# A change to a kernel

A Trainium2 kernel in raw Bass. Each change is traced through the code before it is run; then its result is given, and at the end why.

## The inputs

From the reference program:

~~~python
D_MODEL = 1024
BATCH = 1
SEQ = 128
DEPTH = 2
DEC_BATCH = 1
DEC_SEQ = 512
PAST_LEN = 128
GRID_W = 64
POOL_WIDTH = 256
POOL_GROUPS = 4
POOL_GROUP_DIM = POOL_WIDTH // POOL_GROUPS
POOL_WINDOWS = (2, 4, 8, 16)
NA_HEADS = 8
NA_HEAD_DIM = 64
NA_WIDTH = NA_HEADS * NA_HEAD_DIM
NA_WIN_ROWS = 8
NA_WIN_COLS = 16
GLA_WIDTH = D_MODEL - POOL_WIDTH - NA_WIDTH
GLA_HEADS = 4
GLA_DV = GLA_WIDTH // GLA_HEADS
GLA_DK = GLA_DV // 2
GLA_KEY_WIDTH = GLA_HEADS * GLA_DK
GLA_GATE_RANK = 16
GLA_GATE_TAU = 16.0
GLA_CHUNK = 64
ROPE_THETA = 10000.0
D_FF = -(-8 * D_MODEL // (3 * 256)) * 256
NORM_EPS = 1e-6
IN_SIZES = (POOL_WIDTH, NA_WIDTH, NA_WIDTH, NA_WIDTH, GLA_KEY_WIDTH, GLA_KEY_WIDTH, GLA_WIDTH, GLA_WIDTH, GLA_GATE_RANK, GLA_GATE_RANK)
IN_WIDTH = sum(IN_SIZES)
IN_SPLIT_POINTS = tuple(int(s) for s in np.cumsum(IN_SIZES)[:-1])
kernel_name = 'hybrid_pool_natten_gla_diffusion_step'
~~~

The reference program's inputs, by name, type and shape:

~~~text
x_prompt: float32 [1, 128, 1024]
x_sample: float32 [1, 512, 1024]
c: float32 [1, 1024]
cache_na_k: float32 [1, 2, 8, 128, 64]
cache_na_v: float32 [1, 2, 8, 128, 64]
state_gla_fwd: float32 [1, 2, 4, 32, 64]
state_gla_bwd: float32 [1, 2, 4, 32, 64]
c_ctx: float32 [1024]
w_ada: float32 [2, 1024, 6144]
b_ada: float32 [2, 6144]
norm1_gain: float32 [2, 1024]
norm2_gain: float32 [2, 1024]
w_in: float32 [2, 1024, 2592]
w_pool: float32 [2, 4, 64, 64]
pool_scale: float32 [2, 256]
q_norm_gain: float32 [2, 64]
k_norm_gain: float32 [2, 64]
rel_bias: float32 [2, 8, 15, 31]
w_gate_f: float32 [2, 16, 128]
b_gate_f: float32 [2, 128]
w_gate_b: float32 [2, 16, 128]
b_gate_b: float32 [2, 128]
gla_norm_gain: float32 [2, 64]
w_out: float32 [2, 1024, 1024]
w_ffn_in: float32 [2, 1024, 5632]
w_ffn_out: float32 [2, 2816, 1024]
~~~

## The kernel

This version passes the check below. Parts that the changes do not touch are left out, as marked.

~~~python
import math
from contextlib import ExitStack
import concourse.bass as bass
from concourse import mybir
F32 = mybir.dt.float32
F32R = mybir.dt.float32r
ALU = mybir.AluOpType
ACT = mybir.ActivationFunctionType
P = 128
DEPTH = 2
D = 1024
KT = D // P
LAT, CTX = 512, 128
T = LAT + CTX
HALF = T // 2
TE = T + 2
GW, GR = 64, 8
# ... lines 18 to 24 stand in the diff
NP = T // P
LIMIT = 40.0
LARGEST = math.exp(LIMIT)
TAU = 16.0
T_LR, T_K, T_Q, T_V, T_V1A, T_V1B, T_PAIR = 0, 1, 2, 3, 4, 5, 6
T_POOL = T_PAIR + 3 * PAIRS
T_G = T_POOL + 2
T_OUT = T_G + 2
T_FF = T_OUT + KT
OUT_AT = [T_FF + 2 * PLAIN + KT * c for c in range(len(FF_CHUNKS))]
NT = OUT_AT[-1] + KT
WN = NT // 2
NPAR, NLATE = 3, 6
KK_SLOTS = 4
LRW = 32
NHID = sum(FF_CHUNKS)
NMOD = 48
SHIFT1, SCALE1, GATE1, SHIFT2, SCALE2, GATE2 = range(0, NMOD, KT)
ADA_SLOTS, GM_SLOTS, MOD_SLOTS = 10, 4, 3
NMADE = GATE2 - GATE1
MADE_PAIRS = (range(NMADE // 2), range(4, NMADE // 2))
PAIR_STEP = (2, 2, 3, 3, 4, 5, 5, 6, 7, 8, 9, 10)
TURN_STEP = (4, 7, 11)
EVACUATED = [T_LR, T_K, T_Q, T_V, T_V1B] + list(range(T_PAIR, T_OUT))
NEV = len(EVACUATED)
def made_pair(l, q):
    return sum(len(m) for m in MADE_PAIRS[:l]) + (q - MADE_PAIRS[l].start if l < DEPTH else 0)
def kts_of(t):
    if t in (T_V1A, T_V1B):
        return KT // 2
    for n, start in zip(FF_CHUNKS, OUT_AT):
        if start <= t < start + KT:
            return n
    return KT
HALF_K = KT // 2
BLOCK = HALF_K * P
CHUNK_UNITS = [n - (0 if c else PLAIN) for c, n in enumerate(FF_CHUNKS)]
FIRST_OF = [sum(CHUNK_UNITS[:c]) for c in range(len(FF_CHUNKS))]
NUNIT = sum(CHUNK_UNITS)
NBLOCK = 7 * NUNIT
ROUND = 4
COMBOS = ("b11", "t1", "b21", "t2", "b22", "t3", "t4")
COMBO_OF = {"A11": "b11", "S1": "t1", "A22": "t4", "S2": "t2", "A12": "b21", "S4": "b22", "S3": "t3"}
SUM_ORDER = ("S1", "S2", "S4", "S3")
def blocks_of(c):
    out, n = [], CHUNK_UNITS[c]
    for i in range(n):
        out += [(i, "A11"), (i, "S1")] + ([(i - 1, "A22")] if i else []) + [(i, k) for k in ("S2", "A12", "S4", "S3")]
    return out + [(n - 1, "A22")]
BLOCKS = [blocks_of(c) for c in range(len(FF_CHUNKS))]
def block_slot(c, b):
    last = len(BLOCKS[c]) - 1
    return {last - 2: 2, last - 1: 3, last: 2}.get(b, b % ROUND)
def slot_before(c, b):
    return max([a for a in range(b) if block_slot(c, a) == block_slot(c, b)], default=None)
def slot_last(c, p):
    return max(b for b in range(len(BLOCKS[c])) if block_slot(c, b) // 2 == p)
def blocks_done(l, c, b):
    return l * NBLOCK + 7 * FIRST_OF[c] + b + 1
def lows_made(l, c, i, kind):
    group = "A" if kind[0] == "A" else "S"
    mine = [b for b in BLOCKS[c] if b[1][0] == group]
    before_ = (3 if group == "A" else 4) * (l * NUNIT + FIRST_OF[c])
    return before_ + mine.index((i, kind)) + 1
def sums_made(l, c, i, kind):
    return 4 * (l * NUNIT + FIRST_OF[c] + i) + SUM_ORDER.index(kind) + 1
def hid_row(j):
    return j - max(sum(FF_CHUNKS[:c]) for c in range(len(FF_CHUNKS)) if sum(FF_CHUNKS[:c]) <= j)
def unit_pair(c, i):
    return (CHUNK_UNITS[c] - 1 - i) % 2
def pair_loads(l, c, i):
    seen = 0
    for l_ in range(DEPTH):
        for c_, n in enumerate(CHUNK_UNITS):
            for i_ in range(n):
# ... lines 100 to 106 stand in the diff
    def take(key, n):
        if n:
            at[key] = (len(rows), n)
            rows.extend(rest[:n])
            del rest[:n]
    for l in range(DEPTH):
        for c, n in enumerate(CHUNK_UNITS):
            if c == 0:
                for j in range(PLAIN):
                    take((l, "plain", j), 0)
# ... lines 117 to 123 stand in the diff
C_G1, C_G2, C_PS, C_QG, C_KG, C_BF, C_BB, C_LG = 0, 8, 16, 18, 19, 20, 21, 22
C_SEL = 23
NSMALL = 27
V_GROUPS = (0, 16, 8, 24, 40, 32, 48)
BLOCK_GROUPS = ((0, 1), (2, 3), (3, 4), (5, 6))
KEY_START = (0, 8, 24, 32)
BIAS_KIND = (0, 1, 1, 2)
HEAD_STEPS, TAIL_STEPS = 10, 14
GEMM_STEPS = HEAD_STEPS * PAIRS + TAIL_STEPS
FIRST_UNIT = 13
TURN, VALUES = 2, 4
STEPS = FIRST_UNIT + HEAD_STEPS * PAIRS + VALUES + 2
MMS = 6 * KT
NHALVED = T_OUT - T_PAIR
OUT_ORDER = (2, 3, 4, 0, 1, 6, 7, 5)
EARLY = 5 * 6
UNITS = 5
NU = PAIRS * UNITS
CTX_UNIT = 4
HEAD_PRODUCTS, TAIL_PRODUCTS = (16, 16, 16, 16, 16, 16, 12, 12, 12, 12), (12, 12, 12, 12, 16, 16, 16)
def product_at(step):
    n, at = divmod(min(step, HEAD_STEPS * PAIRS), HEAD_STEPS)
    tail = min(step - HEAD_STEPS * PAIRS, TAIL_STEPS)
    if tail <= 0:
        return n * 3 * MMS + sum(HEAD_PRODUCTS[:at])
    return (3 * PAIRS + tail // 7 * 2) * MMS + sum(TAIL_PRODUCTS[:tail % 7])
def parts_done(step):
    last = [product_at(step - 1), product_at(step)] if step else [0, 0]
    return [divmod(m, 2) for m in range(2 * NHALVED) if last[0] < (m + 1) * MMS // 2 <= last[1]]
def tiles_done(step):
    return [n for n, half in parts_done(step) if half]
def units_at(step, lag):
    n = step - FIRST_UNIT - lag
    return [divmod(n // 2, UNITS)] if n % 2 == 0 and 0 <= n // 2 < NU else []
def gla_scores_at(step):
    return [j for j in range(NP) if step == 2 + j]
def gla_outs_at(step):
    return [j for j in range(NP) if step == 3 + j]
EARLY_FILLS, LATE_FILLS = ("vtr",), ("qsum", "ksum", "gsum", "pool")
def x_fills_at(step):
    out = [("go", j) for j in gla_outs_at(step)]
    out += [("vtr", c, i) for c in range(PAIRS) for i in range(2) if step == 10 * c + 11 + 2 * i]
    out += [("gsum", i, h) for i in range(2) for h in range(2) if step == 10 * i + 11 + h]
    out += [("qsum", c, h) for c in range(PAIRS) for h in range(2) if step == 10 * c + 4 + 2 * h]
    out += [("ksum", c, h) for c in range(PAIRS) for h in range(2) if step == 10 * c + 8 + h]
    out += [("pool", i, h) for i in range(2) for h in range(2) if step == 47 + 3 * i + h]
    return out
FILLS = {
    "S": ["a1", "n1", "zf", "rk", "kdf", "va0", "ufa"] + [("sc", j) for j in range(NP)]
    + ["n2"],
    "P": ["a2", "n1", "zf", "rk", "kdp", "va0", "ufb", "g1_0", "g2_0", "g1_1", "g2_1", "g1_2", "g2_2", "n2"],
    "O": ["b1", "c1", "zb", "kdb", "rq", "va1", "uba"] + [("go", j) for j in range(NP)]
    + [("pv", c, u) for c in range(PAIRS) for u in range(UNITS)],
    "X": ["b2", "c2", "zb", "rq", "va1", "ubb"] + [f for g in range(STEPS) for f in x_fills_at(g)],
}
ROOTS = ["n1", ("q", 0), ("k", 0), ("g", 0), ("q", 1), ("k", 1), ("g", 1), ("q", 2), ("k", 2), ("q", 3), ("k", 3), "n2"]
NR = len(ROOTS)
ONCE = {"a1", "a2", "b1", "b2", "c1", "c2"} | {f"g{n}_{i}" for n in (1, 2) for i in range(MADE_PAIRS[1].start // 4)}
def before(bank, name, l):
    first = FILLS[bank]
    return first.index(name) if l == 0 else len(first) + [f for f in first if f not in ONCE].index(name)
def after(bank, name, l):
    return before(bank, name, l) + 1
def norms(l, name):
    return l * (NR - 2) + ROOTS.index(name) - 1
# ... lines 189 to 194 left out
def acc_uses(l, t):
    slot = acc_slot(t)
    uses = [u for u in range(NT) if u != T_V1A and acc_slot(u) == slot]
    return l * len(uses) + uses.index(t)
def halved(l, t):
    return l * NHALVED + t - T_PAIR
def evacs(l, t):
    return l * NEV + EVACUATED.index(t)
class Count:
    def __init__(self):
        self.n = 0
    def up(self):
        self.n += 1
        return self.n
def build(nc, a, out):
    ctx = ExitStack()
    with ctx:
        def sb(name, shape, dt=F32, stack=ctx):
            return stack.enter_context(nc.sbuf_tensor(name, shape, dt))
        def sem(name):
            return ctx.enter_context(nc.semaphore(name))
        x = sb("x", [P, KT, T])
        combo = {}
        with ExitStack() as first:
            for n in ("b22", "t3", "t4"):
                combo[n] = [sb(f"{n}_{part}", [P, HALF_K, HALF], F32R, first) for part in ("hi", "lo")]
            copy1, copy2 = sb("copy1", [P, HALF], F32, first), sb("copy2", [P, HALF], F32, first)
            copy5 = [sb(f"copy5_{i}", [P, HALF], F32, first) for i in range(2)]
        h_hi, h_lo = sb("h_hi", [P, KT, TE], F32R), sb("h_lo", [P, KT, TE], F32R)
        raw = [sb(f"w_raw{p}", [P, KT * P]) for p in range(2)]
        w_hi = [sb(f"w_hi{p}", [P, KT * P], F32R) for p in range(2)]
        w_lo = [sb(f"w_lo{p}", [P, KT * P], F32R) for p in range(2)]
        mats = sb("mats", [P, 4, P])
        ident, blocks, ones, swap = (mats[:, i, :] for i in range(4))
        rope = sb("rope", [P, 2, T])
        causal = sb("causal", [P, 512])
        heads4 = sb("heads4", [P, 4])
        edges = sb("edges", [P, 2, 2, 2, 8])
        inv_w = sb("inv_w", [P, 2])
        small_all = sb("small_all", [P, DEPTH, NSMALL])
        b_ada = sb("b_ada", [P, DEPTH * NMOD])
        mods = sb("mods", [P, DEPTH * NMOD, 2])
        rstd = sb("rstd", [P, T])
        shift_cols = sb("shift_cols", [P, 2, 2])
        cond_rows = sb("cond_rows", [P, 2, D])
        gain = sb("gain", [P, 2, KT, 2])
        state_in = sb("state_in", [P, DEPTH, 2, CHUNK])
        cond = sb("cond", [P, KT, 32])
        wgate = sb("wgate", [P, 2 * P])
        wpool = sb("wpool", [P, 2, P])
        PADT = T + 32
        LAT0, CTX0 = 8, LAT + 24
        tmp = sb("tmp", [P, 2, PADT])
        padded = sb("padded", [P, PADT])
        root = sb("root", [P, T])
        with ExitStack() as first:
            ada = [sb(f"w_ada{s}", [P, KT * P], F32, first) for s in range(ADA_SLOTS)]
        with ExitStack() as first:
            kq = sb("kq", [P, 2, T], F32, first)
            kr = sb("kr", [P, T], F32, first)
            qr = sb("qr", [P, T], F32, first)
            z = sb("z", [P, 2, T], F32, first)
            zl = sb("zl", [P, 2, T], F32, first)
            bcum = sb("bcum", [P, 2, T], F32, first)
            kdT = sb("kdT", [P, 2, NP, P], F32, first)
            kk = sb("kk", [P, 2, 2, 2, 4, CHUNK], F32, first)
        with ExitStack() as first:
            row_t, rows_n = [], []
            for i in range(2):
# ... lines 264 to 269 stand in the diff
            for n in ("b11", "t1", "t2", "b21"):
                combo[n] = [sb(f"{n}_{part}", [P, HALF_K, HALF], F32R, first) for part in ("hi", "lo")]
            raw2 = [sb(f"w_unit{i}", [P, KT * P], F32, first) for i in range(2)]
        qn, kn = sb("qn", [P, 2, T]), sb("kn", [P, 2, T])
        ev = sb("ev", [P, T])
        with ExitStack() as first:
            lrT = sb("lrT", [P, T], F32, first)
        means1 = sb("means1", [P, T])
        vT = sb("vT", [P, T])
        with ExitStack() as first:
            gm = [sb(f"w_gm{i}", [P, KT * P], F32, first) for i in range(GM_SLOTS - 1)]
        bias = sb("bias", [P, 2, 3, 384])
        ctx_k, ctx_v = sb("ctx_k", [P, PAIRS, P]), sb("ctx_v", [P, 512])
        gla_o = sb("gla_o", [P, 2, T])
        row_stat = sb("row_stat", [P, 3, 4])
        decay = sb("decay", [P, 2, NCH])
        refs = sb("refs", [P, 2, T // SUB])
        final = sb("final", [P, 2, CHUNK])
        with ExitStack() as first:
            q_heads = [sb(f"q_heads{i}", [P, 2, 4, P], F32, first) for i in range(2)]
        gate = sb("gate", [P, 2, T])
        v_tok1 = sb("v_tok1", [P, 8, P])
        with ExitStack() as first:
            gm.append(sb("w_gm3", [P, KT * P], F32, first))
        v_tok = [sb("v_tok0", [P, 8, P]), v_tok1]
        with ExitStack() as first:
            neg_s = sb("neg_s", [P, 2, 384], F32, first)
            prob = sb("prob", [P, 2, 384], F32, first)
            probT = sb("probT", [P, 2, 384], F32, first)
        v_la = sb("v_la", [P, NP, 256])
        states = sb("states", [P, 2, NCH, CHUNK])
        att = sb("att", [P, 2, 4, P])
        acc = [ctx.enter_context(nc.psum_tensor(f"acc{p}", [P, 2, 512], F32)) for p in range(2)]
        bank = {n: ctx.enter_context(nc.psum_tensor(f"bank_{n}", [P, 512], F32)) for n in "SP"}
        pair = ctx.enter_context(nc.psum_tensor("banks_OX", [P, 2, 512], F32))
        bank |= {n: pair[:, i, :] for i, n in enumerate("OX")}
        head_s, head_p = (bank["S"], acc[1][:, 0, :]), (bank["P"], acc[1][:, 1, :])
        products = pair[:].rearrange("p b n -> p (b n)")
        S, PT, O, X = (bank[n] for n in "SPOX")
        par_in, late_in, cond_in, cond_made, layer_in = (
            sem(n) for n in ("par_in", "late_in", "cond_in", "cond_made", "layer_in"))
        x_in = [sem(f"x_in{i}") for i in range(KT // 2)]
        gm_in, gm_used = [sem(f"gm_in{i}") for i in range(GM_SLOTS)], sem("gm_used")
        ada_in = [sem(f"ada_in{s}") for s in range(ADA_SLOTS)]
        ada_used, shift_made = sem("ada_used"), sem("shift_made")
        lr_in, lr_done = sem("lr_in"), sem("lr_done")
        rows_in, rows_made, mod_used, mod_in = sem("rows_in"), sem("rows_made"), sem("mod_used"), [sem(f"mod_in{p}") for p in range(MOD_SLOTS)]
        raw_in, hi_made, lo_made, tile_done, acc_free, k_out = (
            [sem(f"{n}{p}") for p in range(2)]
            for n in ("raw_in", "hi_made", "lo_made", "tile_done", "acc_free", "k_out"))
        bias_in = [sem(f"bias_in{k}") for k in range(3)]
        half_done, half_free = sem("half_done"), sem("half_free")
        full = {n: sem(f"full_{n}") for n in "SPOX"}
        free = {n: sem(f"free_{n}") for n in "SPOX"}
        pt_full, pt_free = sem("pt_full"), sem("pt_free")
        sq_made, sq_added, sum_zeroed = sem("sq_made"), sem("sq_added"), sem("sum_zeroed")
        gla_sq, root_made, norm_done = sem("gla_sq"), sem("root_made"), sem("norm_done")
        gains_made, h_hi_made, h_made = sem("gains_made"), sem("h_hi_made"), sem("h_made")
        row_made, silu_made, hid_made = sem("row_made"), sem("silu_made"), sem("hid_made")
        log_made, args_made, rope_made, exps_made = (sem(n) for n in ("log_made", "args_made", "rope_made", "exps_made"))
        kd_made, qi_made, qe_made = sem("kd_made"), sem("qi_made"), sem("qe_made")
# ... lines 331 to 388 left out
        def _(sp):
# ... lines 390 to 407 left out
            for l in range(DEPTH):
# ... lines 409 to 465 left out
                def load_unit(c, i):
                    if i >= CHUNK_UNITS[c]:
# ... lines 468 to 475 left out
                    elif c:
                        last = CHUNK_UNITS[c - 1] - 1
# ... lines 478 to 484 left out
                for t in range(T_OUT, T_FF + 2 * PLAIN):
# ... lines 486 to 490 left out
                for c, start in enumerate(OUT_AT):
                    n = CHUNK_UNITS[c]
                    pair_first = [i for i in range(2) if unit_pair(c, i) == 0]
                    if c == 0:
                        for j in range(PLAIN):
# ... lines 496 to 535 left out
        def _(pool):
# ... lines 537 to 542 left out
            for l in range(DEPTH):
# ... lines 544 to 554 left out
                for t in range(T_FF + 2, T_FF + 2 * PLAIN):
                    low(t)
                for c, start in enumerate(OUT_AT):
                    for b, (i, kind) in enumerate(BLOCKS[c]):
                        if b == len(BLOCKS[c]) - 1:
# ... lines 560 to 571 left out
        def _(act):
# ... lines 573 to 604 left out
            for l in range(DEPTH):
# ... lines 606 to 779 left out
                def block_high(c, b):
                    i, kind = BLOCKS[c][b]
                    pair_ = unit_pair(c, i)
                    if kind[0] == "A":
                        act.wait_ge(unit_in[pair_], 32 * pair_loads(l, c, i))
                    else:
                        act.wait_ge(unit_sums, sums_made(l, c, i, kind))
                    earlier = slot_before(c, b)
                    if earlier is None:
                        p = block_slot(c, b) // 2
                        act.wait_ge(tile_done[p], 1 + slot_uses(l, OUT_AT[c] + p))
                    else:
                        act.wait_ge(block_done, blocks_done(l, c, earlier))
                    act.activation(in_slot(w_hi, c, b), weight(pair_, kind), ACT.Copy).then_inc(block_hi, 1)
                def out_high(c, m):
                    if m < 2:
                        act.wait_ge(block_done, blocks_done(l, c, slot_last(c, m)))
                    high(OUT_AT[c] + m)
                def unit_high_rows(c, i):
                    u = FIRST_OF[c] + i
                    j = PLAIN + u
                    act.wait_ge(hid_made, l * NHID + j + 1)
                    row = y_hi[:, hid_row(j), :]
                    act.activation(row[:, 0:HALF], bank_a(u), ACT.Copy)
                    act.activation(row[:, HALF:T], bank_c(u), ACT.Copy).then_inc(hid_hi, 1)
                def combo_high(name):
                    if name in ("b22", "t3"):
                        srcs = [part_of[{"b22": "b22", "t3": "b12"}[name]]]
                    else:
                        srcs = [part_of[{"b11": "b11", "b21": "b21", "t4": "b21"}[name]]] if name not in ("t1", "t2") else [t[:] for t in row_t]
                    f32_made = {"t1": 1, "t3": 2, "t2": 3, "t4": 4}
                    if name in f32_made:
                        act.wait_ge(row_t_made, 4 * l + f32_made[name])
                    else:
                        act.wait_ge(rows_shifted, (l + 1) * KT)
                    dst, n = combo[name][0], HALF_K // len(srcs)
                    for i, src in enumerate(srcs):
                        ins = act.activation(dst[:, i * n:(i + 1) * n, :], src, ACT.Copy)
                    ins.then_inc(combo_hi, 1)
                def plain_high_rows(j):
                    act.wait_ge(hid_made, l * NHID + j + 1)
                    act.activation(y_hi[:, j, :], tmp[:, 1, 0:T], ACT.Copy).then_inc(hid_hi, 1)
                for j in range(PLAIN):
                    g = T_FF + 2 * j
                    if j + 1 < PLAIN:
                        high(g + 2)
                    else:
                        block_high(0, 0)
                    act.wait_ge(acc_free[0], 1 + acc_uses(l, g) + 1)
                    for s, cols in STREAMS:
                        ins = act.activation(tmp[:, 0, cols], tmp[:, 0, cols], ACT.Silu, bias=shift_cols[:, 0, s:s + 1])
                    ins.then_inc(silu_made, 1)
                    if j == 0:
                        for k in range(KT):
                            act.wait_ge(rows_scaled, l * KT + k + 1)
                            row = rows_n[k // HALF_K][:, k % HALF_K, :]
                            for s, cols in STREAMS:
                                ins = act.activation(row[:, cols], row[:, cols], ACT.Identity,
                                                     bias=mods[:, l * NMOD + SHIFT2 + k, s:s + 1])
                            ins.then_inc(rows_shifted, 1)
                    if j in (1, 2):
# ... lines 841 to 850 stand in the diff
                made = PLAIN
                for c, start in enumerate(OUT_AT):
                    blocks, at = BLOCKS[c], 2 if c == 0 else 0
                    def highs_after(b):
                        nonlocal at
                        while at < len(blocks) and (slot_before(c, at) is None or slot_before(c, at) <= b):
                            block_high(c, at)
                            at += 1
                    if c == 0:
                        combo_high("b22")
                    else:
                        highs_after(-1)
                    for b, (i, kind) in enumerate(blocks):
                        u = FIRST_OF[c] + i
                        n = l * NUNIT + u
                        act.wait_ge(block_done, blocks_done(l, c, b))
                        if kind == "A11":
                            act.wait_ge(c11_made, n)
                            act.activation(copy1[:], bank_a(u), ACT.Copy).then_inc(copy1_made, 1)
                        if kind == "S1":
                            if u >= 2:
                                act.wait_ge(c22_made, n - 1)
                            act.activation(copy5[u % 2][:], bank_c(u), ACT.Copy).then_inc(copy5_made, 1)
                        if kind == "S2":
                            act.wait_ge(c12_made, n)
                            act.activation(copy2[:], bank_a(u), ACT.Copy).then_inc(copy2_made, 1)
                            if i:
                                unit_high_rows(c, i - 1)
                        if kind == "S4":
                            act.wait_ge(c11_made, n + 1)
                            act.activation(tmp[:, 0, 0:HALF], bank_b, ACT.Silu).then_inc(half_silu, 1)
                        if kind == "S3":
                            act.wait_ge(c12_made, n + 1)
                            act.activation(bank_c(u), bank_c(u), ACT.Silu).then_inc(half_silu, 1)
                        if b == len(blocks) - 4:
                            out_high(c, 0)
                        if c == 0 and b == 1:
                            combo_high("t3")
                        highs_after(b)
                        if c == 0 and b == 2:
                            plain_high_rows(PLAIN - 1)
                            combo_high("t4")
                    out_high(c, 1)
                    unit_high_rows(c, CHUNK_UNITS[c] - 1)
                    if c < len(OUT_AT) - 1:
                        for m in range(2, KT):
                            high(start + m)
                    else:
                        act.preload_act_table_set("natural_log_exp_and_others")
                        for m in range(KT):
                            if m + 2 < KT:
                                high(start + 2 + m)
                            elif l + 1 < DEPTH and m == KT - 1:
                                high(T_K, l + 1)
                            if l + 1 < DEPTH:
                                next_rows(l + 1, 0, m, start)
                        if l + 1 < DEPTH:
                            high(T_Q, l + 1)
        @block.vector
        def _(dve):
# ... lines 911 to 962 left out
            for l in range(DEPTH):
                small = small_all[:, l, :]
                def take(b, name):
                    dve.wait_ge(full[b], after(b, name, l))
# ... lines 967 to 973 left out
                def root_of(name):
                    dve.wait_ge(root_made, l * NR + ROOTS.index(name) + 1)
# ... lines 976 to 1013 left out
                def rotate(i, t, b0, b1, name, dst):
                    dve.wait_ge(row_made, 1 + evacs(l, t) + 1)
                    dve.tensor_tensor(tmp[:, 0, 0:T], kq[:, i, :], rope[:, 0, :], ALU.mult)
                    for half, b in enumerate((b0, b1)):
                        take(b, name)
# ... lines 1019 to 1037 left out
                for d, (b0, b1, name, col) in enumerate((("S", "P", "zf", C_BF), ("O", "X", "zb", C_BB))):
                    for half, b in enumerate((b0, b1)):
                        take(b, name)
# ... lines 1041 to 1066 left out
                take("S", "kdf")
                dve.tensor_copy(kdT[:, 0, 0:4, :], S[:].rearrange("p (n f) -> p n f", f=P)).then_inc(free["S"], 1)
                take("P", "kdp")
                dve.tensor_copy(kdT[:, :, 4, :], PT[:, 0:2 * P].rearrange("p (d f) -> p d f", f=P)).then_inc(free["P"], 1)
                take("O", "kdb")
# ... lines 1072 to 1080 left out
                for b, n, cols in (("S", 4, slice(0, 4)), ("P", 1, slice(4, 5))):
                    take(b, "va0")
# ... lines 1083 to 1104 left out
                for b, n, cols in (("O", 4, slice(0, 4)), ("X", 1, slice(4, 5))):
                    take(b, "va1")
# ... lines 1107 to 1109 left out
                for b, name in (("S", "ufa"), ("P", "ufb"), ("O", "uba"), ("X", "ubb")):
                    take(b, name)
# ... lines 1112 to 1138 left out
                def gla_mask(j):
                    take("S", ("sc", j))
# ... lines 1141 to 1149 left out
                def gla_take(j):
                    for hp, b in enumerate("OX"):
                        take(b, ("go", j))
                        dve.tensor_copy(gla_o[:, hp, j * P:(j + 1) * P], bank[b][:, 0:P]).then_inc(free[b], 1)
                def square_mean(name):
                    take("X", name)
# ... lines 1156 to 1191 left out
                for g in range(STEPS + 1):
# ... lines 1193 to 1212 left out
                    for c, b in units_at(g, VALUES + 1):
                        take("O", ("pv", c, b))
# ... lines 1215 to 1221 left out
                    for name in x_fills_at(g - 1):
                        if name[0] == "vtr":
                            take("X", name)
# ... lines 1225 to 1227 left out
                        if name[0] == "pool":
                            take("X", name)
# ... lines 1230 to 1241 left out
                    for i, at in list(enumerate(TURN_STEP))[MADE_PAIRS[l].start // 4:]:
                        if g == at:
                            take("P", f"g2_{i}")
# ... lines 1245 to 1312 left out
                def scaled_rows(k):
                    dst = rows_n[k // HALF_K][:, k % HALF_K, :]
# ... lines 1315 to 1318 left out
                def combo_low(name):
                    dve.wait_ge(combo_hi, l * len(COMBOS) + COMBOS.index(name) + 1)
                    srcs = [t[:] for t in row_t] if name in ("t1", "t2") else [part_of[{"t3": "b12", "t4": "b21"}.get(name, name)]]
                    n = HALF_K // len(srcs)
# ... lines 1323 to 1326 left out
                def row_differences(name):
                    if name == "t3":
                        dve.wait_ge(row_t_made, 4 * l + 1)
                    elif name != "t1":
                        dve.wait_ge(combo_lo, l * len(COMBOS) + COMBOS.index({"t2": "t1", "t4": "t2"}[name]) + 1)
# ... lines 1332 to 1344 left out
                def weight_sum(c, i, kind):
                    if i >= CHUNK_UNITS[c]:
                        return
                    pair_ = unit_pair(c, i)
                    dve.wait_ge(unit_in[pair_], 32 * pair_loads(l, c, i))
                    one, two_, op = {"S1": ("A21", "A22", ALU.add), "S2": ("S1", "A11", ALU.subtract),
                                     "S4": ("A12", "S2", ALU.subtract), "S3": ("A11", "A21", ALU.subtract)}[kind]
                    if kind != "S1":
                        dve.wait_ge(sum_low, lows_made(l, c, i, SUM_ORDER[SUM_ORDER.index(kind) - 1]))
                    elif i:
                        dve.wait_ge(sum_low, lows_made(l, c, i - 1, "S3"))
                    else:
                        dve.wait_ge(acc_free[0], 1 + acc_uses(l, OUT_AT[c]))
                    dve.tensor_tensor(weight(pair_, kind), weight(pair_, one), weight(pair_, two_), op).then_inc(unit_sums, 1)
                def sum_block_low(c, i, kind):
                    if i >= CHUNK_UNITS[c]:
                        return
                    b = BLOCKS[c].index((i, kind))
                    dve.wait_ge(block_hi, blocks_done(l, c, b))
                    dve.tensor_tensor(in_slot(w_lo, c, b), weight(unit_pair(c, i), kind), in_slot(w_hi, c, b).bitcast(F32),
                                      ALU.subtract).then_inc(sum_low, 1)
                def block_of(c, i, kind):
                    dve.wait_ge(block_done, blocks_done(l, c, BLOCKS[c].index((i, kind))))
                def take_c22(c, i):
                    u = FIRST_OF[c] + i
                    block_of(c, i, "S3")
                    dve.wait_ge(copy5_made, l * NUNIT + u + 1)
                    dve.tensor_tensor(tmp[:, 1, HALF:T], copy5[u % 2][:], bank_a(u), ALU.add).then_inc(c22_made, 1)
                def second_half(c, i):
                    u = FIRST_OF[c] + i
                    dve.wait_ge(half_silu, 2 * (l * NUNIT + u) + 2)
                    dve.wait_ge(c22_made, l * NUNIT + u + 1)
                    dve.tensor_tensor(bank_c(u), bank_c(u), tmp[:, 1, HALF:T], ALU.mult)
                def first_half(c, i):
                    u = FIRST_OF[c] + i
                    block_of(c, i, "A22")
                    dve.tensor_tensor(bank_a(u), bank_a(u), tmp[:, 0, 0:HALF], ALU.mult).then_inc(hid_made, 1)
                def unit_low_rows(c, i):
                    u = FIRST_OF[c] + i
                    j = PLAIN + u
                    dve.wait_ge(hid_hi, l * NHID + j + 1)
                    hi_, lo_ = y_hi[:, hid_row(j), :].bitcast(F32), y_lo[:, hid_row(j), :]
                    dve.tensor_tensor(lo_[:, 0:HALF], bank_a(u), hi_[:, 0:HALF], ALU.subtract)
                    dve.tensor_tensor(lo_[:, HALF:T], bank_c(u), hi_[:, HALF:T], ALU.subtract).then_inc(hid_lo, 1)
                def take_c11(c, i):
                    u = FIRST_OF[c] + i
                    block_of(c, i, "A12")
                    dve.wait_ge(copy1_made, l * NUNIT + u + 1)
                    dve.tensor_tensor(bank_b, bank_b, copy1[:], ALU.add).then_inc(c11_made, 1)
                def take_c12(c, i):
                    u = FIRST_OF[c] + i
                    block_of(c, i, "S4")
                    dve.wait_ge(copy2_made, l * NUNIT + u + 1)
                    dve.tensor_tensor(bank_c(u), bank_c(u), copy2[:], ALU.add).then_inc(c12_made, 1)
                def plain_low_rows(j):
                    dve.wait_ge(hid_hi, l * NHID + j + 1)
                    dve.tensor_tensor(y_lo[:, j, :], tmp[:, 1, 0:T], y_hi[:, j, :].bitcast(F32),
                                      ALU.subtract).then_inc(hid_lo, 1)
                for j in range(PLAIN):
                    g = T_FF + 2 * j
                    dve.wait_ge(tile_done[0], 1 + slot_uses(l, g) + 1)
                    if l or j:
                        dve.wait_ge(hid_made, l * NHID + j)
                    dve.tensor_tensor(two(tmp[:, 0, 0:T]), acc_all(0), two(rstd[:]), ALU.mult)
                    dve.tensor_copy(shift_cols[:, 0, :], acc[0][:, 1, HALF:HALF + 2]).then_inc(acc_free[0], 1)
                    if j == 0:
                        for k in range(KT):
                            scaled_rows(k)
                    if j == 1:
                        dve.wait_ge(rows_shifted, (l + 1) * KT)
                        row_differences("t1")
                        combo_low("b11")
# ... lines 1417 to 1428 stand in the diff
                    dve.tensor_copy(shift_cols[:, 1, :], acc[1][:, 1, HALF:HALF + 2]).then_inc(acc_free[1], 1)
                    if j == PLAIN - 1:
                        weight_sum(0, 0, "S2")
                        combo_low("b22")
                        sum_block_low(0, 0, "S2")
                        weight_sum(0, 0, "S4")
                    dve.wait_ge(acc_free[1], 1 + acc_uses(l, g + 1) + 1)
                    dve.wait_ge(silu_made, l * PLAIN + j + 1)
                    for s, cols in STREAMS:
                        ins = dve.scalar_tensor_tensor(out=tmp[:, 1, cols], in0=tmp[:, 1, cols],
                                                       scalar=shift_cols[:, 1, s:s + 1], in1=tmp[:, 0, cols],
                                                       op0=ALU.add, op1=ALU.mult)
                    ins.then_inc(hid_made, 1)
                    if j == 1:
                        row_differences("t3")
                    late_mods("plain", j)
                    if j < PLAIN - 1:
                        plain_low_rows(j)
                for c, start in enumerate(OUT_AT):
                    for i in range(CHUNK_UNITS[c]):
                        if i:
                            take_c22(c, i - 1)
                        if c == 0 and i == 1:
                            combo_low("t4")
                        if c or i:
                            sum_block_low(c, i, "S2")
                            weight_sum(c, i, "S4")
                        if i:
                            second_half(c, i - 1)
                        late_mods("unit", FIRST_OF[c] + i)
                        sum_block_low(c, i, "S4")
                        weight_sum(c, i, "S3")
                        if i:
                            first_half(c, i - 1)
                        if c == i == 0:
                            combo_low("t3")
                        sum_block_low(c, i, "S3")
                        weight_sum(c, i + 1, "S1")
                        if c == i == 0:
                            plain_low_rows(PLAIN - 1)
                        if i:
                            unit_low_rows(c, i - 1)
                        take_c11(c, i)
                        sum_block_low(c, i + 1, "S1")
                        weight_sum(c, i + 1, "S2")
                        take_c12(c, i)
                    last = CHUNK_UNITS[c] - 1
                    take_c22(c, last)
                    second_half(c, last)
                    first_half(c, last)
                    unit_low_rows(c, last)
                    if c == len(OUT_AT) - 1 and l + 1 < DEPTH:
                        dve.memset(squares, D * EPS / P).then_inc(sum_zeroed, 1)
                        gains(l + 1, 0, 0, KT)
                    for m in range(KT):
                        update(start + m, m, GATE2)
                        if c < len(OUT_AT) - 1 and m == KT - 2:
                            weight_sum(c + 1, 0, "S1")
                        late_mods("out", c, m)
                        if c < len(OUT_AT) - 1:
                            if m == KT - 2:
                                sum_block_low(c + 1, 0, "S1")
                                weight_sum(c + 1, 0, "S2")
                        elif m and l + 1 < DEPTH:
                            scaled_low(l + 1, 0, m - 1)
                if l + 1 < DEPTH:
                    scaled_low(l + 1, 0, KT - 1)
        @block.tensor
        def _(pe):
            sel = small_all[:, 0, C_SEL:C_SEL + 4]
            def row_products(to, n, pair_w):
                for kk in range(KT // 2):
                    for m, w in enumerate(pair_w):
                        for e in range(2):
                            k, quarter = 2 * kk + e, 32 * (2 * m + e)
                            mm = pe.matmul(to[quarter:quarter + 32, n * P:(n + 1) * P],
                                           cond[:, k, :], w[:, k * P:(k + 1) * P],
                                           start=kk == 0, stop=kk == KT // 2 - 1, tile_position=(0, quarter))
                return mm
            def turn_rows(to, src, n):
                for i in range(n):
                    mm = pe.matmul(to[:, 4 * i:4 * i + 4], src[:, i * P:(i + 1) * P], sel, start=True, stop=True)
                return mm
            def first_pairs(b, first, n, at=0, done=True):
                for i in range(n):
                    pair_w = []
                    for r in (2 * (first + i), 2 * (first + i) + 1):
                        pe.wait_ge(ada_in[r % ADA_SLOTS], 16 * (r // ADA_SLOTS + 1))
                        pair_w.append(ada[r % ADA_SLOTS])
                    row_products(bank[b], at + i, pair_w).then_inc(ada_used, 1)
                if done:
                    pe.wait_ge(ada_used, first + n)
                    pe.sem_inc(full[b], 1)
            pe.wait_ge(cond_made, 1)
            first_pairs("S", 0, 2)
            pe.wait_ge(par_in, 16 * NPAR)
            pe.wait_ge(free["S"], 1 + after("S", "a1", 0))
            turn_rows(PT, means1, 2).then_inc(full["P"], 1)
            for l in range(DEPTH):
# ... lines 1528 to 1858 left out
                                pe.sem_inc(full["P"], 1)
# ... lines 1860 to 1873 left out
                stage(T_FF + 2, 2 * PLAIN - 2, h_hi, h_lo)
                def unit_block(c, b):
                    i, kind = BLOCKS[c][b]
# ... lines 1877 to 1882 left out
                    if u == 0:
                        pe.wait_ge(combo_lo, l * len(COMBOS) + COMBOS.index(COMBO_OF[kind]) + 1)
                    to, opens = {"A11": (bank_a(u), True), "S1": (bank_c(u), True), "A22": (bank_a(u), False),
                                 "S2": (bank_a(u), False), "A12": (bank_b, True), "S4": (bank_c(u), False),
                                 "S3": (bank_a(u), False)}[kind]
                    if kind == "A11":
                        if u < 2:
                            pe.wait_ge(free["SP"[u]], 1 + after("SP"[u], "n2", l))
                        else:
                            pe.wait_ge(hid_lo, 1 + l * NHID + PLAIN + u - 1)
                    if kind == "S1" and i < 2:
# ... lines 1894 to 1899 left out
                    if kind == "S2":
                        pe.wait_ge(copy1_made, n + 1)
                    if kind == "S4":
# ... lines 1903 to 1909 left out
                    for k in range(HALF_K):
                        for w, part in ((w_h, c_h), (w_h, c_l), (w_l, c_h)):
                            first_, last_ = k == 0 and w is w_h and part is c_h, k == HALF_K - 1 and w is w_l
# ... lines 1913 to 1915 left out
                for c, (n, start) in enumerate(zip(FF_CHUNKS, OUT_AT)):
                    for b in range(len(BLOCKS[c]) - 1):
                        unit_block(c, b)
                    made = l * NHID + sum(FF_CHUNKS[:c])
                    u = FIRST_OF[c] + CHUNK_UNITS[c] - 1
# ... lines 1921 to 1934 left out
                    unit_block(c, len(BLOCKS[c]) - 1)
# ... lines 1936 to 1955 left out
def layout(i):
# ... lines 1957 to 1976 left out
    for l in range(DEPTH):
# ... lines 1978 to 1990 left out
        t[T_FF:T_FF + 2 * PLAIN:2], t[T_FF + 1:T_FF + 2 * PLAIN:2] = win[:PLAIN], win[NHID:NHID + PLAIN]
        units[l * NUNIT:(l + 1) * NUNIT, 0] = win[PLAIN:NHID]
        units[l * NUNIT:(l + 1) * NUNIT, 1] = win[NHID + PLAIN:]
# ... lines 1994 to 2076 left out
~~~

## The check

Each version is built for the chip and then run in the instruction-level simulator with its race detector on. The run must end, and the outputs must be finite and agree with the reference within bounds. A version can fail by a data race, a semaphore race, a deadlock, NaN or inf, wrong values, a read of memory that it has not written, or a refusal by the build. The simulator fills memory that was never written with NaN and refuses most reads of bytes that still belong to an earlier tile.

## Change 1, to the kernel above

~~~diff
--- before.py
+++ after.py
@@ -18,7 +18,7 @@
 EPS = 1e-6
 PAIRS = 4
 FF_CHUNKS = (8, 7, 7)
-PLAIN = 4
+PLAIN = 3
 SUB = 16
 CHUNK = 64
 NCH = T // CHUNK
@@ -100,7 +100,7 @@
                 seen += unit_pair(c_, i_) == unit_pair(c, i)
                 if (l_, c_, i_) == (l, c, i):
                     return seen
-ROWS_OUT = ((1, 1, 1, 1, 1, 1, 1, 0), (2, 1, 1, 1, 1, 1, 1, 0), (0,) * KT)
+ROWS_OUT = ((1, 1, 1, 1, 1, 1, 1, 0), (1, 1, 1, 1, 1, 1, 1, 0), (0,) * KT)
 def late_rows():
     rows, at = [], {}
     rest = [*range(GATE2, NMOD + GATE1 + 2 * MADE_PAIRS[1].start), *range(NMOD + GATE2, 2 * NMOD)]
@@ -117,7 +117,7 @@
             for i in range(n):
                 take((l, "unit", FIRST_OF[c] + i), int((l == 0 or c == 0) and FIRST_OF[c] + i > 0))
             for m in range(KT):
-                take((l, "out", c, m), (ROWS_OUT[c][m] if l == 0 else int(c == 0 and m < 5)))
+                take((l, "out", c, m), (ROWS_OUT[c][m] if l == 0 else int(c == 0 and m < KT + 1 - CHUNK_UNITS[0])))
     assert not rest
     return rows, at
 LATE_ROWS, ROWS_AT = late_rows()
@@ -264,6 +264,7 @@
                 sb(f"y_plain{i}", [P, PLAIN - 1, T], F32, first)
                 row_t.append(sb(f"row_t{i}", [P, HALF_K // 2, HALF], F32, first))
                 rows_n.append(sb(f"rows_n{i}", [P, HALF_K, T], F32, first))
+                sb(f"y_rest{i}", [P, KT - PLAIN - HALF_K, T], F32, first)
         y_hi, y_lo = sb("y_hi", [P, KT, T], F32R), sb("y_lo", [P, KT, T], F32R)
         with ExitStack() as first:
             mod_w = [sb(f"mod_w{p}", [P, D], F32, first) for p in range(MOD_SLOTS)]
@@ -841,10 +842,10 @@
                         combo_high(("b11", "b21")[j - 1])
                     if j + 1 < PLAIN:
                         high(g + 3)
-                    else:
-                        block_high(0, 1)
                     if j in (1, 2):
                         combo_high(("t1", "t2")[j - 1])
+                    if j == PLAIN - 1:
+                        block_high(0, 1)
                     if j < PLAIN - 1:
                         plain_high_rows(j)
                 act.wait_ge(tile_done[1], 1 + slot_uses(l, OUT_AT[0] + 1))
@@ -1417,12 +1418,11 @@
                     if j == 2:
                         combo_low("t1")
                         row_differences("t2")
-                    if j == 3:
                         combo_low("b21")
+                        weight_sum(0, 0, "S1")
                         combo_low("t2")
+                        sum_block_low(0, 0, "S1")
                         row_differences("t4")
-                        weight_sum(0, 0, "S1")
-                        sum_block_low(0, 0, "S1")
                     dve.wait_ge(tile_done[1], 1 + slot_uses(l, g + 1) + 1)
                     dve.wait_ge(hid_lo, 1 + l * NHID + j)
                     dve.tensor_tensor(two(tmp[:, 1, 0:T]), acc_all(1), two(rstd[:]), ALU.mult)
~~~

### Trace

1. Hunks in order.
 - `PLAIN` 4 to 3: `CHUNK_UNITS` becomes [5, 7, 7], `NUNIT` 19, `OUT_AT` 36, 44, 52, and `BLOCKS[0]` grows from 28 to 35 blocks.
 - `ROWS_OUT` and `take` for "out": distribution of the late modulation rows.
 - `y_rest`: a spacer inside the overlay under `y_hi`/`y_lo`.
 - Activation queue: `block_high(0, 1)` moves behind `combo_high("t2")`.
 - Vector queue: `combo_low("b21")`, `combo_low("t2")`, `row_differences("t4")` and the S1 sum fold into j == 2.

2. Does `assert not rest` hold? `rest` has 32 + 8 = 40 rows. Layer 0 takes 18 for units plus 7 + 7, which is 32. Layer 1 takes 4 for units plus m < 8 + 1 - 5 = 4, which is 8. The total is 40. GATE2 rows come first: four are made in the units, so `update(start + m, ...)` keeps a lead of four.

3. Does the overlay still line up? Each half is 2 (`y_plain`) + 1 (`row_t`) + 4 (`rows_n`) + 1 (`y_rest`) = 8 rows of T, equal to `y_hi`. Plain rows 0 and 1 lie in `y_plain`; row 2 lies on `row_t`. Row 2 is written after b == 2, behind `plain_high_rows`' wait for the `hid_made` of j == 2, which Vector makes after `row_differences("t4")`, so `row_t` is dead. Unit 0 goes to row 3, on `rows_n`; `hid_made` from `first_half(0, 0)` follows `combo_low("t4")` on the Vector queue. No overlap is left open here.

4. Is the combo order kept? Activation gives b11, t1 (j = 1), b21, t2 (j = 2), b22, t3, t4, which matches `COMBOS`. `row_t_made` rises t1, t3, t2, t4, matching `f32_made`. At j = 2 Vector waits for b21 at `combo_hi` 3, sums S1, waits for t2 at 4, then for `block_hi` 2. Activation's `block_high(0, 1)` comes after t2 and needs S1, already queued earlier on Vector. No cycle. The S1 wait on `acc_free[0]` is met by the `shift_cols` copy at the top of j = 2.

5. `unit_pair(0, 0)` is now (5 - 1 - 0) % 2 = 0, formerly 1. `pair_loads` follows it. The load code for chunk 0 is left out, so nothing is concluded from it.

6. The block ring for chunk 0 now has last = 34. `block_slot` sends 32 to 2, 33 to 3 and 34 to 2; others are b % 4. By `blocks_of`, unit 4 holds 27 A11, 28 S1, 29 A22 of unit 3, 30 S2, 31 A12, 32 S4, 33 S3, then 34 A22. Thus `slot_before(0, 32)` is 30, since 30 % 4 = 2. With n = 4, S4 of the last unit was block 25, with 22 before it and S2 at 23. With n = 7, S4 is 46, with 42 before it and S2 at 44. Previously the reused slot was always released before S2; now S2 itself is the releasing block.

7. Does that ordering matter to Activation? Block 32 is issued by `highs_after(b)` only when `slot_before(c, at) <= b`, so at b = 30 and no earlier. Within b = 30 the kind is S2, and the code first runs `unit_high_rows(c, i - 1)` with i = 4. That waits `hid_made` >= l*22 + 3 + 3 + 1, which is 7 in layer 0. `highs_after(30)` stands behind it on the same queue. The PSUM page of the Trainium skill states that ScalarE and VectorE queues are strict FIFO.

8. Who makes the seventh `hid_made`? Three come from the plain loop, then one from each `first_half`; the seventh is `first_half(0, 3)`. On Vector at c = 0, i = 4 the order is `take_c22(0, 3)`, `sum_block_low(0, 4, "S2")`, `weight_sum` S4, `second_half(0, 3)`, `late_mods`, `sum_block_low(c, i, "S4")`, `weight_sum` S3, then `first_half(c, i - 1)`. The S4 low waits `block_hi >= blocks_done(0, 0, 32)` = 33. Activation has issued blocks 0 to 31, so `block_hi` stops at 32.

9. The ring closes: Activation waits for `first_half(0, 3)`; Vector, ahead of that instruction, waits for the high part of block 32; block 32 is behind Activation's wait. The printed increments offer no other source: `block_hi` rises only in `block_high`, and `hid_made` only in the plain loop and `first_half`. Middle trip for contrast: unit 2 has S2 at 16 and S4 at 18, with `slot_before` 14, so block 18 is issued at b = 14, ahead of `unit_high_rows` at 16. Only the last unit of the five-unit chunk is caught.

10. Remaining place: `out_high(0, 0)` at b = 31 waits for `slot_last(0, 0)` = 29, which would be met, but that point is never reached. The row budget, overlay and combo order hold. The stall in layer 0, chunk 0, unit 4 depends on no timing, so the forecast is a deadlock between the Activation and Vector queues.

Verdict before the run: it deadlocks (chance of passing: 3 in 100).

### Result

The version deadlocked.

~~~text
DeadlockException: Deadlock detected!
simulate(): machine quiescent with 20 timeline(s) still parked — deadlock:
  core 0 I-11876: parked on SemWait { wait: SyncWait { sync_type: semaphore, id: 204, ant_name: Some("sum_low"), wait_mode: sem_ge_imm, wait_value: Some(19), wait_reg: None }, receive_overhead_ns: 12 }
  core 0 I-2157: parked on SemWait { wait: SyncWait { sync_type: semaphore, id: 172, ant_name: Some("hid_made"), wait_mode: sem_ge_imm, wait_value: Some(7), wait_reg: None }, receive_overhead_ns: 8 }
  core 0 I-301: parked on SemWait { wait: SyncWait { sync_type: semaphore, id: 203, ant_name: Some("plain_low"), wait_mode: sem_ge_imm, wait_value: Some(15), wait_reg: None }, receive_overhead_ns: 0 }
  core 0 I-5714: parked on SemWait { wait: SyncWait { sync_type: semaphore, id: 201, ant_name: Some("block_hi"), wait_mode: sem_ge_imm, wait_value: Some(33), wait_reg: None }, receive_overhead_ns: 7 }
  core 0 I-863: parked on SemWait { wait: SyncWait { sync_type: semaphore, id: 136, ant_name: Some("hi_made0"), wait_mode: sem_ge_imm, wait_value: Some(18), wait_reg: None }, receive_overhead_ns: 35 }
[cut]
~~~

## Trying a fix

Steps 6 to 9 found it: `hid_made` 7 is Activation's wait, `block_hi` 33 Vector's, for block 32; `sum_low` 19 is its low. The list is cut. Slots released before S2 are needed; `block_slot` supplies them for blocks 32 and 33, which also leaves `out_high` last.

~~~diff
--- before.py
+++ after.py
@@ -75,5 +75,5 @@
 def block_slot(c, b):
     last = len(BLOCKS[c]) - 1
-    return {last - 2: 2, last - 1: 3, last: 2}.get(b, b % ROUND)
+    return {last - 4: 0, last - 3: 1, last - 2: 2, last - 1: 3, last: 2}.get(b, b % ROUND)
 def slot_before(c, b):
     return max([a for a in range(b) if block_slot(c, a) == block_slot(c, b)], default=None)
~~~

Blocks 30 to 33 now follow 28, 29, 26 and 27 in their slots, so Activation issues all four by b = 29, ahead of `unit_high_rows` at 30. Seven-unit chunks keep their slots, and `slot_last(0, 0)` becomes 31, met where `out_high` stands. Blocks 30 and 31 have a reuse distance of only two, though S2's sum precedes its copy. A left-out slot formula or a second fault in later loads or layer 1 remains the main risk. Chance of passing: 80 in 100.

The patched version passed the check.

The run confirms that the new slots end the deadlock in both layers; nothing was run on a chip. The patch cures the fault and keeps the whole change. The high copies of blocks 30 and 31 now wait for blocks 28 and 29, no longer 26 and 27. The words "leaves `out_high` last" in the try hold for slots 0 and 1 only: block 34's `block_high`, in slot 2, follows `out_high(0, 0)`, at b = 32. How `in_slot` maps a slot to its buffer stands in left-out lines, so the printed code alone does not show that the new slots are sound; the passing run does not contradict it.

## Why change 1 failed

An in-order queue must issue a slot's refill before any wait whose source needs that refill. Here the row copy waits for `first_half`, which Vector runs behind the S4 low, so, with `highs_after` behind the row copy, S4's slot had to be free by the block before S2. In four- and seven-unit chunks `block_slot` happened to give that; no printed line required it. A chip would hang too: the waits are the program's own, and the Trainium skill's page on debugging hangs lists unsatisfiable semaphore waits as a cause.

The trace in hindsight. Steps 6 to 8 hold and decided it. Step 5 left the chunk 0 loads open, since their lines are left out, and step 4's `acc_free[0]` claim depends on `acc_slot`, also left out. The patched version keeps the row split, overlay and combo order of this change, so the check raised nothing against them on its run; no run tested those hunks one by one.

To carry over. When a unit count changes a slot map with special last entries, recompute for each chunk which block frees each reused slot. Then check that the engine refilling the slot does not wait, ahead of the refill, for anything that the other engine issues only after that refill.
